# A change to a kernel

A Trainium2 kernel in raw Bass. Each change is traced through the code before it is run; then its result is given, and at the end why.

## The inputs

From the reference program:

~~~python
D_MODEL = 1024
BATCH = 1
SEQ = 512
DEPTH = 2
DEC_BATCH = 8
DEC_SEQ = 4
PAST_LEN = 4096
PAGE_SIZE = 128
D_MIX = 2 * D_MODEL
D_CONV = D_MIX // 2
D_SSD = D_MIX - D_CONV
SSD_HEAD_DIM = 64
SSD_HEADS = D_SSD // SSD_HEAD_DIM
SSD_GROUPS = 2
SSD_HEADS_PER_GROUP = SSD_HEADS // SSD_GROUPS
SSD_STATE = 128
SSD_CONV = 4
SSD_CHUNK = 128
SHORT_CONV = 3
D_XBC = D_SSD + 2 * SSD_GROUPS * SSD_STATE
D_IN_PROJ = 3 * D_CONV + D_SSD + D_XBC + SSD_HEADS
D_FF = 2816
N_EXPERTS = 8
TOP_K = 2
D_FF_EXPERT = D_FF // TOP_K
N_DENSE = (DEPTH + 1) // 2
N_MOE = DEPTH // 2
EPS = 1e-6
kernel_name = 'hymba_style_shortconv_ssd_hybrid_step'
~~~

The reference program's inputs, by name, type and shape:

~~~text
x_prompt: float32 [1, 512, 1024]
x_sample: float32 [8, 4, 1024]
c_prompt: float32 [1, 1024]
c_sample: float32 [8, 1024]
state_conva: float32 [2, 8, 2, 1024]
state_convb: float32 [2, 8, 3, 1536]
state_ssm: float32 [2, 8, 16, 64, 128]
ada_w: float32 [2, 1024, 6144]
ada_b: float32 [2, 6144]
norm_pre_mix: float32 [2, 1024]
norm_post_mix: float32 [2, 1024]
norm_pre_ffn: float32 [2, 1024]
norm_post_ffn: float32 [2, 1024]
w_in: float32 [2, 1024, 5648]
w_out: float32 [2, 2048, 1024]
conva_w: float32 [2, 3, 1024]
convb_w: float32 [2, 4, 1536]
convb_b: float32 [2, 1536]
dt_bias: float32 [2, 16]
a_log: float32 [2, 16]
d_skip: float32 [2, 16]
ssd_norm: float32 [2, 1024]
ffd_w_gate: float32 [1, 1024, 2816]
ffd_w_up: float32 [1, 1024, 2816]
ffd_w_down: float32 [1, 2816, 1024]
moe_router: float32 [1, 1024, 8]
moe_w_gate: float32 [1, 8, 1024, 1408]
moe_w_up: float32 [1, 8, 1024, 1408]
moe_w_down: float32 [1, 8, 1408, 1024]
~~~

## The kernel

This version passes the check below. Parts that the changes do not touch are left out, as marked.

~~~python
from contextlib import ExitStack
import numpy as np
import concourse.bass as bass
from concourse import mybir
ALU = mybir.AluOpType
ACT = mybir.ActivationFunctionType
F32 = mybir.dt.float32
F32R = mybir.dt.float32r
AX_X = mybir.AxisListType.X
P = 128
D = 1024
KT = D // P
# ... lines 13 to 15 left out
T = SEQ + NS
HALF = T // 2
DEPTH = 2
HEADS, HD, NST = 16, 64, 128
# ... lines 20 to 22 left out
CH = 128
NCH = SEQ // CH
XBC = 12
FT = 11
NE = 8
NEXP = (2, NE)
CAP = 256
CAPT = CAP // P
MAXU = (2 * T + NE * (CAP - 1)) // CAP
SLAB = KT * P
SLABMAX = FT * P
# ... lines 34 to 37 left out
MOD_AT = {(0, "pre_mix"): (4, 5), (0, "cum"): (6,), (0, "gate"): (7,), (0, "post_mix"): (8, 9), (0, "pre_ffn"): (10, 11),
# ... lines 39 to 48 left out
CONST, NCONST = columns(("tri", P), ("ident", P), ("ones", 1), ("tri_seq", NS), ("same_seq", NS), ("in_seq", NB),
                        ("eps", 1), ("before", NE * NE))
N_XBC, N_MIX, N_GU, N_DOWN = XBC, 4 * KT, 2 * FT, KT
EP = (N_GU + N_DOWN) // 2
LAYER_PAIRS = (N_XBC + N_MIX + 2 * KT) // 2 + NEXP[0] * EP
class Tally:
    def __init__(self, sem, engine):
        self.sem, self.engine, self.base, self.n = sem, engine, 0, 0
    def step(self, ins):
        ins.then_inc(self.sem, 1)
        self.n += 1
    def settle(self):
        self.engine.wait_ge(self.sem, self.base + self.n)
    def enter(self, i, each):
        outer = (self.base, self.n, each)
        self.base, self.n = self.base + self.n + i * each, 0
        return outer
    def leave(self, outer, times):
        base, n, each = outer
        assert self.n == each, (self.n, each)
        self.base, self.n = base, n + times * each
def hybrid_decoder(nc, xT, cT, pack, const, count, w_router, s_conva, s_convb, s_ssm, w_ada, w_xbc, w_mix, w_out, w_gu0, w_dn0, w_gu1,
                   w_dn1, yT, o_ap, o_bp, o_sp, o_as, o_bs, o_ss):
    x_spill = nc.dram_tensor("x_spill", [P, KT * T], F32).ap()
    w_gu, w_dn = (w_gu0, w_gu1), (w_dn0, w_dn1)
    with ExitStack() as ctx:
        def sb(name, shape, dt=F32, where=ctx):
            return where.enter_context(nc.sbuf_tensor(name, shape, dt))
        def sem(name):
            return ctx.enter_context(nc.semaphore(name))
# ... lines 79 to 91 stand in the diff
        h_hi = sb("h_hi", [P, KT, T], F32R)
        h_lo = sb("h_lo", [P, KT, T], F32R)
        xreg = sb("xreg", [P, KT * T])
        wreg = sb("wreg", [P, 6480])
        with ExitStack() as mixer:
# ... lines 97 to 100 left out
        with ExitStack() as experts:
            hid_hi = sb("hid_hi", [P, FT, T], F32R, experts)
            hid_lo = sb("hid_lo", [P, FT, T], F32R, experts)
            f = sb("f", [P, KT, T], F32, experts)
        with ExitStack() as routed:
            htok_hi = sb("htok_hi", [P, NCH + 1, D], F32R, routed)
            htok_lo = sb("htok_lo", [P, NCH + 1, D], F32R, routed)
            G = sb("G", [P, NCH + 1, CAP], F32R, routed)
            Gt = sb("Gt", [P, CAPT, T], F32R, routed)
            hidu_hi = sb("hidu_hi", [P, FT, CAP], F32R, routed)
            hidu_lo = sb("hidu_lo", [P, FT, CAP], F32R, routed)
            place = sb("place", [P, NCH + 1, NE], F32, routed)
            before_c = sb("before_c", [P, NCH + 2, NE], F32, routed)
            n_units = sb("n_units", [P, NE], F32, routed)
            end_unit = sb("end_unit", [P, NE], F32, routed)
            is_expert = sb("is_expert", [P, MAXU + 1, NE], F32, routed)
            of_unit = sb("of_unit", [P, MAXU + 1], F32, routed)
            first_of = sb("first_of", [P, MAXU + 1], F32, routed)
            own8 = sb("own8", [P, NCH + 1, NE], F32, routed)
            own_place = sb("own_place", [P, NCH + 1], F32, routed)
# ... lines 121 to 127 stand in the diff
            return cst[:, a:b]
        def prm(layer, name):
            a, b = PACK[name]
            return par[:, layer, a:b]
        def view(buf, at, *shape):
            v = buf[:, at:at + int(np.prod(shape))]
            if len(shape) == 2:
                v = v.rearrange("p (a b) -> p a b", a=shape[0])
            if len(shape) == 3:
                v = v.rearrange("p (a b c) -> p a b c", a=shape[0], b=shape[1])
            return v
# ... lines 139 to 142 left out
        def over(v, n):
            return v.unsqueeze(len(v.shape)).broadcast_to([*v.shape, n])
        ident, tri, ones = con("ident"), con("tri"), con("ones").to_broadcast([P, P])
# ... lines 146 to 151 left out
        S = view(xreg, 2048, GROUPS, GH * HD)
# ... lines 153 to 156 left out
        x_st = [raw[:, j // 2, SLAB + CH * (j % 2):SLAB + CH * (j % 2 + 1)] for j in range(GT)]
        B_st = raw[:, 0, SLAB + 2 * CH:SLAB + 3 * CH]
        dA_st = raw[:, 1, SLAB + 2 * CH:SLAB + 2 * CH + GH]
# ... lines 160 to 163 left out
        S0 = view(wreg, 0, GROUPS, GH * HD)
        xe_s = view(wreg, 1024, D)
        Bt_s = view(wreg, 2048, 2 * NST)
        Bm = view(wreg, 2304, 2 * NST)
        ecum_s = view(wreg, 2560, HEADS, NS)
        yo_s = view(wreg, 3072, KT, NS)
        yd_s = view(wreg, 3328, KT, NS)
        ub = view(wreg, 3584, 3 + T)
        acc = view(wreg, 4131, T)
        gc_s = view(wreg, 4675, T)
        ya_f = view(wreg, 5219, T)
        dt_t = view(wreg, 5763, 5, HEADS)
        dA = view(wreg, 5843, 5, HEADS)
        cum = view(wreg, 5923, 5, HEADS)
        wend = view(wreg, 6003, 5, HEADS)
        dec = view(wreg, 6083, NCH, HEADS)
        dec_s = view(wreg, 6147, NB, HEADS)
        dA_s = view(wreg, 6275, NB, HEADS)
        nap = view(wreg, 6403, KT, 2)
        nbp = view(wreg, 6419, XBC, 3)
        expA = view(wreg, 6455, HEADS)
        sp_x = view(wreg, 4131, 5, HEADS)
        sp_e = view(wreg, 4211, 5, HEADS)
        sp_t = view(wreg, 4291, 5, HEADS)
        sp_l = view(wreg, 4371, 5, HEADS)
        sp_r = view(wreg, 4451, 5, HEADS)
        yb_t = (acc, ub[:, 0:T])
        rg = (gc_s, ya_f)
        sq = view(wreg, 0, KT, T)
        rstd = view(wreg, KT * T, T)
        ta = view(wreg, KT * T + T, T)
        tb = view(wreg, KT * T + 2 * T, T)
        smp = view(wreg, KT * T + 3 * T, KT, NS)
        f_routed = sq
# ... lines 198 to 203 stand in the diff
        pm = view(wreg, 1064, 5)
        rank = view(wreg, 1072, 5, NE)
        cmp = view(wreg, 1152, NE, NE)
        cmq = view(wreg, 1216, NE, NE)
# ... lines 208 to 213 stand in the diff
        taken = [sem("taken0"), sem("taken1")]
        ada_landed = [sem("ada_landed0"), sem("ada_landed1")]
        ada_used = sem("ada_used")
        ada_out = sem("ada_out")
        cond_ready = sem("cond_ready")
        sq_ready, stat_done, rstd_ready = sem("sq_ready"), sem("stat_done"), sem("rstd_ready")
        smp_ready, t_ready, hhi_ready, h_ready = sem("smp_ready"), sem("t_ready"), sem("hhi_ready"), sem("h_ready")
        x_ready = sem("x_ready")
        act_steps, dve_steps = sem("act_steps"), sem("dve_steps")
# ... lines 223 to 237 left out
        hidhi_ready, hid_ready = sem("hidhi_ready"), sem("hid_ready")
        logits_done, router_x, router_e, comb_ready = (sem("logits_done"), sem("router_x"), sem("router_e"),
                                                       sem("comb_ready"))
# ... lines 241 to 247 stand in the diff
        yehi_ready, ye_ready, scattered = sem("yehi_ready"), sem("ye_ready"), sem("scattered")
        f_added, units_over = sem("f_added"), sem("units_over")
        FIRST, USES = [], []
        pair = 0
        for L in range(DEPTH):
            FIRST.append({"xbc": pair, "mix": pair + N_XBC // 2, "outA": pair + (N_XBC + N_MIX) // 2,
                          "outB": pair + (N_XBC + N_MIX + KT) // 2, "exp": pair + (N_XBC + N_MIX) // 2 + KT})
# ... lines 255 to 260 left out
        def mod_bank(place, n):
            return {"cum": 6, "gate": 4, "post_ffn": 4 + n % 2}.get(place, 6 + n % 2)
        def sums(idx):
# ... lines 264 to 269 stand in the diff
            sp.dma_start(cst[:, :], const).then_inc(params_in, 16)
            sp.dma_start(par[:, :, :].rearrange("p l n -> p (l n)"), pack).then_inc(params_in, 16)
            sp.dma_start(router[:, :], w_router).then_inc(params_in, 16)
            sp.dma_start(xreg[:, :], xT).then_inc(x_in, 16)
            def load_pair(m, src, cols):
                for s in range(2):
                    sp.wait_ge(lo_split, m * 2 + s + 1)
                    sp.dma_start(raw[:, s, 0:cols], src(s)).then_inc(raw_landed[s], 16)
            for L in range(DEPTH):
                first = FIRST[L]
                with sp.Fori(0, N_XBC // 2) as i:
                    load_pair(i + first["xbc"], lambda s: w_xbc[L, i * 2 + s], SLAB)
                with sp.Fori(0, N_MIX // 2) as i:
                    load_pair(i + first["mix"], lambda s: w_mix[L, i * 2 + s], SLAB)
                with sp.Fori(0, KT) as i:
                    load_pair(i + first["outA"], lambda s: w_out[L, i * 2 + s], SLAB)
                def expert(u, e):
                    with sp.Fori(0, FT) as j:
                        load_pair(u * EP + j + first["exp"], lambda s: w_gu[L][e, j * 2 + s], SLAB)
                    with sp.Fori(0, N_DOWN // 2) as j:
                        load_pair(u * EP + j + (FT + first["exp"]), lambda s: w_dn[L][e, j * 2 + s], SLABMAX)
                if L == 0:
                    with sp.Fori(0, NEXP[0]) as e:
                        expert(e, e)
                else:
# ... lines 295 to 301 stand in the diff
        @block.gpsimd
        def _(pool):
            def ada_load(n):
                for q in range(4):
                    pool.wait_ge(ada_used, n * 4 + (q + 1))
                    pool.dma_start(adaw[:, q % 2, :], w_ada[n, q]).then_inc(ada_landed[q % 2], 16)
# ... lines 308 to 312 left out
            for L in range(DEPTH):
# ... lines 314 to 327 left out
                with pool.Fori(0, KT) as i:
                    pool.wait_ge(chunk_pe, i + (KT * L + 1))
                    for j in range(GT):
                        nc.gpsimd.tensor_copy(x_st[j], mix[:, (i % 2) * GT + j, bass.ds((i // 2) * CH, CH)])
                    nc.gpsimd.tensor_copy(B_st, mix[:, i % 2 + B0, bass.ds((i // 2) * CH, CH)])
                    nc.gpsimd.tensor_copy(dA_st, dA[:, i // 2, bass.ds((i % 2) * GH, GH)]).then_inc(staged, 1)
                    pool.wait_ge(chunk_act, i * 2 + (1 + 2 * KT * L))
                    nc.gpsimd.tensor_tensor(Ce, Ce, mix[:, i % 2 + C0, bass.ds((i // 2) * CH, CH)].unsqueeze(
                        1).broadcast_to([P, GH, CH]), ALU.mult).then_inc(chunk_Ce, 1)
# ... lines 337 to 342 left out
                ada_loads(L, "gate")
# ... lines 344 to 355 left out
                pool.dma_start(z.rearrange("p k t -> p (k t)"), x_spill if L else xT).then_inc(x_back, 16)
                ada_loads(L, "post_mix")
                ada_loads(L, "pre_ffn")
# ... lines 359 to 365 stand in the diff
                ada_loads(L, "post_ffn")
# ... lines 367 to 378 stand in the diff
                st.settle()
                nc.scalar.activation(to, to, ACT.Exp, scale=-0.5).then_inc(rstd_ready, 1)
            def modulate(L, nth, shift):
                act.wait_ge(smp_ready, 2 * L + nth + 1)
                nc.scalar.copy(h_hi[:, :, SEQ:T], smp).then_inc(hhi_ready, 1)
                base = (2 * L + nth) * KT
                outer = None
                with act.Fori(0, KT) as k:
                    outer = st.enter(k, 1)
# ... lines 388 to 390 left out
                    st.settle()
                    nc.scalar.copy(h_hi[:, k, 0:SEQ], sq[:, k, 0:SEQ]).then_inc(hhi_ready, 1)
                st.leave(outer, KT)
            act.wait_ge(params_in, 64)
            nc.scalar.activation(cond[:, :, :], cond[:, :, :], ACT.Silu).then_inc(cond_ready, 1)
            for s in range(2):
                hi(0, s, SLAB)
            act.wait_ge(x_in, 16)
            for L in range(DEPTH):
                first = FIRST[L]
# ... lines 401 to 406 left out
                act.wait_ge(dt_x, 2 * L + 1)
                st.step(nc.scalar.activation(expA, prm(L, "a_log"), ACT.Exp))
                st.settle()
# ... lines 410 to 415 stand in the diff
                        used(i + first["xbc"], s)
                        act.wait_ge(conv_done, t + (1 + (XBC + KT) * L))
                        nc.scalar.copy(halves(ub[:, 3:3 + T]), bank(s)).then_inc(taken[s], 1)
                        hi(i + (first["xbc"] + 1), s, SLAB)
                        act.wait_ge(conv_done, t + (2 + (XBC + KT) * L))
                        nc.scalar.activation(mix[:, t, :], acc, ACT.Silu).then_inc(xbc_ready, 1)
# ... lines 422 to 430 left out
                with act.Fori(0, KT) as i:
                    mA, mB = i * 2 + first["mix"], i * 2 + (first["mix"] + 1)
                    used(mA, 0)
                    nc.scalar.copy(halves(gc_s), bank(0)).then_inc(taken[0], 1)
                    hi(mB, 0, SLAB)
# ... lines 436 to 439 left out
                    used(mA, 1)
                    hi(mB, 1, SLAB)
                    act.wait_ge(taken[0], mB + 2)
                    nc.scalar.copy(ya_hi[:, i, :], ya_f).then_inc(yahi_ready, 1)
                    hi(mB + 1, 0, SLAB)
                    used(mB, 1)
# ... lines 446 to 451 stand in the diff
                    act.wait_ge(gy_ready, k + (KT * L + 1))
                    nc.scalar.activation(mix[:, k + XBC, :], mix[:, k, :], ACT.Square).then_inc(sq_ready, 1)
                for g in range(GROUPS):
                    make_rstd(NORMS * L + GATE + g, D // GROUPS, rg[g])
                act.wait_ge(state_out, 16 * (L + 1))
                with act.Fori(0, KT // 2) as i:
                    for s in range(2):
                        used(i + first["outA"], s)
                        nc.scalar.copy(halves(x[:, i * 2 + s, :]), bank(s)).then_inc(taken[s], 1)
                        hi(i + (first["outA"] + 1), s, SLAB)
                        act.wait_ge(ybf_ready, i * 2 + (s + 1 + KT * L))
                        nc.scalar.copy(h_hi[:, i * 2 + s, :], yb_t[s]).then_inc(ybhi_ready, 1)
# ... lines 464 to 467 left out
                def second_half(i, ahead):
                    for s in range(2):
                        used(i + first["outB"], s)
                        if ahead:
                            hi(i + (first["outB"] + 1), s, SLAB)
                        act.wait_ge(taken[s], i + (first["outB"] + 2))
# ... lines 474 to 480 left out
                    nc.scalar.activation(sq[:, k, :], x[:, k, :], ACT.Square).then_inc(sq_ready, 1)
                make_rstd(NORMS * L + PRE_FFN, D, rstd)
                modulate(L, 1, 3 * KT)
# ... lines 484 to 501 stand in the diff
                        with act.Fori(0, N_DOWN // 2 - 1) as j:
                            for s in range(2):
                                used(m0 + FT + j, s)
                                hi(m0 + FT + 1 + j, s, SLABMAX)
# ... lines 506 to 511 stand in the diff
                        for part, to in enumerate((htok_hi, htok_lo)):
                            act.wait_ge(tok_turned, 2 * c + part + 1)
                            nc.scalar.copy(to[0:rows, c, :].rearrange("p (a b) -> p a b", a=2),
                                           ps[0:rows, 2 * part:2 * part + 2, :]).then_inc(tok_taken, 1)
                    act.wait_ge(table_ready, 1)
                    n = act.value_load(units[0:1, 0:1], min_val=1, max_val=MAXU)
                    def ye_upper(u, k, s):
                        act.wait_ge(y_turned, u * KT + (k + 1))
                        nc.scalar.activation(ye_hi[:, s, :].rearrange("p (c f) -> p c f", c=CAPT)[:, 0, :],
                                             ps[:, 2 * s + 1, 0:P], ACT.Copy, scale=cj[:, 0:1])
# ... lines 522 to 528 stand in the diff
                            nc.scalar.copy(hu_hi[:, 2 * q:2 * q + 2, :],
# ... lines 530 to 556 stand in the diff
                for k in range(KT):
                    if L == 0:
                        act.wait_ge(taken[k % 2], first["exp"] + EP * NEXP[0] - (N_DOWN // 2) + k // 2 + 2)
                        nc.scalar.activation(sq[:, k, :], f[:, k, :], ACT.Square).then_inc(sq_ready, 1)
                    else:
                        nc.scalar.activation(f[:, k, :], f_routed[:, k, :], ACT.Square).then_inc(sq_ready, 1)
                make_rstd(NORMS * L + POST_FFN, D, rstd)
        @block.vector
# ... lines 565 to 573 stand in the diff
            def link(ins):
                st.step(ins)
                st.settle()
            def coefficients(L, gain, which, one):
# ... lines 578 to 585 left out
            def times_rstd_samples(src):
                link(v.tensor_tensor(smp, src[:, :, SEQ:T], rstd[:, SEQ:T].unsqueeze(1).broadcast_to([P, KT, NS]),
                                     ALU.mult))
                link(v.tensor_tensor(by_seq(smp), by_seq(smp), over(coef[:, :, 1:NM], TS), ALU.mult))
            def modulate(L, nth, idx, gain, shift, scale):
# ... lines 591 to 601 left out
                link(v.tensor_tensor(h_lo[:, :, SEQ:T], smp, h_hi[:, :, SEQ:T].bitcast(F32), ALU.subtract))
                with dve.Fori(0, KT) as k:
                    dve.wait_ge(hhi_ready, k + (base * (KT + 1) + 2))
                    v.tensor_tensor(h_lo[:, k, 0:SEQ], sq[:, k, 0:SEQ], h_hi[:, k, 0:SEQ].bitcast(F32), ALU.subtract
                                    ).then_inc(h_ready, 1)
            def residual(L, idx, gain, gate, src, old, scaled):
                coefficients(L, gain, gate, False)
                dve.wait_ge(rstd_ready, NORMS * L + idx + 1)
                times_rstd_samples(src)
                link(v.tensor_tensor(x[:, :, SEQ:T], smp, old[:, :, SEQ:T], ALU.add))
                with dve.Fori(0, KT) as k:
                    outer = st.enter(k, 1)
                    link(v.tensor_tensor(scaled[:, k, 0:SEQ], src[:, k, 0:SEQ], rstd[:, 0:SEQ], ALU.mult))
                    v.scalar_tensor_tensor(x[:, k, 0:SEQ], scaled[:, k, 0:SEQ], coef[:, k, 0:1], old[:, k, 0:SEQ],
                                           ALU.mult, ALU.add).then_inc(x_ready, 1)
                st.leave(outer, KT)
            def convolve(weights, taps, i, windows, tails, bias, before):
# ... lines 619 to 623 left out
                st.settle()
                for j in range(taps):
                    w = weights[:, bass.ds(i + j * n, 1)]
# ... lines 627 to 630 left out
                    else:
                        st.settle()
# ... lines 633 to 638 left out
            dve.sem_inc(lo_split, PRIME)
# ... lines 640 to 647 left out
            def ada_take(L, n, g, b):
                dve.wait_ge(ada_used, n * 4 + (4 + PRIME))
# ... lines 650 to 654 left out
                v.tensor_tensor(mod[:, L, bass.ds(g * 4, 4), :], modT[:, :, 0:NM],
                                over(prm(L, "ada_b")[:, bass.ds(g * 4, 4)], NM), ALU.add).then_inc(ada_out, 1)
# ... lines 657 to 660 left out
            with dve.Fori(0, 4) as n:
                outer = st.enter(n, 4)
                ada_take(0, n, n, 6)
            st.leave(outer, 4)
            for L in range(DEPTH):
                first = FIRST[L]
# ... lines 667 to 694 left out
                v.tensor_tensor(dA_s[0:NS], dA[0:NS, NCH:NCH + 1, :].broadcast_to([NS, NB, HEADS]),
                                over(con("in_seq")[0:NS], HEADS), ALU.mult).then_inc(dA_ready, 1)
                dve.wait_ge(windows_in, 32 * (L + 1))
                with dve.Fori(0, N_XBC // 2) as i:
                    outer = st.enter(i, 2 * 9)
                    for s in range(2):
                        t = i * 2 + s
                        dve.wait_ge(taken[s], i + (first["xbc"] + 2))
# ... lines 703 to 739 left out
                with dve.Fori(0, KT) as i:
                    outer = st.enter(i, 7 + 7 + 2 + 2 + 3)
# ... lines 742 to 759 left out
                    v.tensor_tensor(E, E, cbm.unsqueeze(1).broadcast_to([P, GH, CH]), ALU.mult).then_inc(chunk_G, 1)
# ... lines 761 to 815 left out
                for s in range(2):
                    dve.wait_ge(taken[s], first["outB"] + 1)
                def second_half(i, ahead):
                    for s in range(2):
# ... lines 820 to 822 left out
                        if ahead:
                            lo(i + (first["outB"] + 1), s, SLAB)
# ... lines 825 to 832 left out
                if L:
# ... lines 834 to 839 left out
                    v.tensor_tensor(pr, pr, over(pm, NE), ALU.subtract).then_inc(router_x, 1)
# ... lines 841 to 843 left out
                    link(v.tensor_tensor(pr, pr, over(pm, NE), ALU.mult))
                    before = con("before").rearrange("p (e j) -> p e j", e=NE)
                    with dve.Fori(0, NCH + 1) as c:
                        outer = st.enter(c, 5)
                        other = pr[:, bass.ds(c, 1), :].broadcast_to([P, NE, NE])
                        own = pr[:, c, :].unsqueeze(2).broadcast_to([P, NE, NE])
# ... lines 850 to 854 left out
                    st.leave(outer, NCH + 1)
# ... lines 856 to 859 left out
                    link(v.tensor_tensor(comb[:, :, :], comb[:, :, :], over(pm, NE), ALU.mult))
                    v.tensor_scalar(rank, rank, 1.0, None, ALU.mult).then_inc(chosen, 1)
                    dve.wait_ge(chosen, 1)
                    dve.wait_ge(iota_in, 16)
# ... lines 864 to 868 left out
                    for c in range(NCH + 1):
                        link(v.tensor_tensor(before_c[:, c + 1, :], before_c[:, c, :],
                                             ps[:, 7, 128 + NE * c:128 + NE * (c + 1)], ALU.add))
                    total = before_c[:, NCH + 1, :]
                    link(v.tensor_scalar(n_units[:, :], total, 0.0, None, ALU.is_gt))
                    for c in range(1, -(-T // CAP)):
                        link(v.tensor_scalar(end_unit[:, :], total, float(c * CAP), None, ALU.is_gt))
                        link(v.tensor_tensor(n_units[:, :], n_units[:, :], end_unit[:, :], ALU.add))
                    link(v.tensor_tensor(cmp, before, n_units[:, :].unsqueeze(1).broadcast_to([P, NE, NE]), ALU.mult))
                    link(v.tensor_reduce(end_unit[:, :], cmp, axis=AX_X, op=ALU.add))
                    link(v.tensor_scalar(own8[:, 0, :], end_unit[:, :], float(CAP), None, ALU.mult))
                    link(v.tensor_tensor(before_c[:, 0:NCH + 1, :], before_c[:, 0:NCH + 1, :],
                                         own8[:, 0:1, :].broadcast_to([P, NCH + 1, NE]), ALU.add))
# ... lines 882 to 885 left out
                    link(v.tensor_tensor(is_expert[:, :, :], end_unit[:, :].unsqueeze(1).broadcast_to([P, MAXU + 1, NE]),
                                         over(iota[:, 0:MAXU + 1], NE), ALU.is_gt))
                    link(v.tensor_reduce(of_unit[:, :], is_expert[:, :, :], axis=AX_X, op=ALU.add))
                    link(v.tensor_scalar(of_unit[:, :], of_unit[:, :], -1.0, float(NE), ALU.mult, ALU.add))
                    link(v.tensor_tensor(is_expert[:, :, :], over(of_unit[:, :], NE),
                                         iota[:, 0:NE].unsqueeze(1).broadcast_to([P, MAXU + 1, NE]), ALU.is_equal))
                    link(v.tensor_scalar(first_of[:, :], iota[:, 0:MAXU + 1], -float(CAP), None, ALU.mult))
                    st.step(v.tensor_copy(units[:, 0:1], end_unit[:, NE - 1:NE]))
                    v.tensor_copy(units[:, 1:MAXU + 2], of_unit[:, :]).then_inc(table_ready, 1)
# ... lines 895 to 911 stand in the diff
                        m0, tiles = e * EP + first["exp"], e * FT
                        with dve.Fori(0, FT - 1) as j:
                            gate_up(m0, tiles, j, SLAB, halves(ta), halves(tb), bank(1), hid_hi, hid_lo)
                        gate_up(m0, tiles, FT - 1, SLABMAX, halves(ta), halves(tb), bank(1), hid_hi, hid_lo)
                        def down(j, cols):
                            for s in range(2):
                                dve.wait_ge(hid_ready, tiles + (FT + 1))
                                used(m0 + FT + j, s)
                                f_k = halves(f[:, j * 2 + s, :])
                                v.tensor_tensor(f_k, f_k, bank(s), ALU.add).then_inc(taken[s], 1)
                                lo(m0 + FT + 1 + j, s, cols)
                            ada_take(1, e * (N_DOWN // 2) + j + NG // 2, e * (N_DOWN // 2) + j, 6)
                        with dve.Fori(0, N_DOWN // 2 - 1) as j:
                            outer = st.enter(j, 4)
                            down(j, SLABMAX)
                        st.leave(outer, N_DOWN // 2 - 1)
                        down(N_DOWN // 2 - 1, SLAB)
                    st.leave(outer2, NEXP[0])
                    residual(L, POST_FFN, "post_ffn", 5, f[:, :, :], x, sq)
                else:
                    ut = Tally(unit_steps, dve)
                    def make_places(u):
                        for src, to in ((comb, own_comb), (place, own_place)):
                            ut.step(v.tensor_tensor(own8[:, :, :], src[:, :, :],
                                                    is_expert[:, bass.ds(u, 1), :].broadcast_to([P, NCH + 1, NE]),
                                                    ALU.mult))
                            ut.settle()
                            ut.step(v.tensor_reduce(to[:, :], own8[:, :, :], axis=AX_X, op=ALU.add))
                            ut.settle()
# ... lines 941 to 947 stand in the diff
                        for c in range(CAPT):
                            ins = v.scalar_tensor_tensor(ye_lo[:, s, c * P:(c + 1) * P], ps[:, 2 * s + 1, c * P:(c + 1) * P],
                                                         cj[:, c:c + 1], ye_hi[:, s, c * P:(c + 1) * P].bitcast(F32),
                                                         ALU.mult, ALU.subtract)
                        ins.then_inc(ye_ready, 1)
                    def add(u, k, s):
                        dve.wait_ge(scattered, u * KT + (k + 1))
                        dve.wait_ge(f_added, u * KT + PRIME)
                        f_k = halves(f_routed[:, k, :])
                        v.tensor_tensor(f_k, f_k, ps[:, 4 + 2 * s:6 + 2 * s, 0:HALF], ALU.add).then_inc(f_added, 1)
                    dve.sem_inc(f_added, PRIME)
                    make_places(0)
                    dve.wait_ge(table_ready, 1)
                    n = dve.value_load(units[0:1, 0:1], min_val=1, max_val=MAXU)
                    with dve.Fori(0, n) as u:
                        outer = ut.enter(u, 5)
                        m0, tiles = u * EP + first["exp"], (u + NEXP[0]) * FT
                        for q in range(KT // 2):
                            dve.wait_ge(lo_gathered, u * (KT // 2) + (q + 1))
# ... lines 967 to 994 stand in the diff
                    v.memset(own8[:, :, :], 0.0).then_inc(units_over, 1)
                    dve.wait_ge(units_over, 1)
                    residual(L, POST_FFN, "post_ffn", 5, f_routed, x, f[:, :, :])
                ada_takes(L, "post_ffn")
        @block.tensor
        def _(pe):
            mm = nc.tensor.matmul
            def slab(m, s, kt, a_hi, a_lo):
                pe.wait_ge(lo_split, m * 2 + (s + 1 + PRIME))
                pe.wait_ge(taken[s], m + 1)
                n = 0
                for k in range(kt):
                    for w, a in ((whi, a_hi), (whi, a_lo), (wlo, a_hi)):
# ... lines 1008 to 1012 left out
            def ada_group(n, b, strict=True):
                pe.wait_ge(ada_out, n + (1 if strict else 0))
                for q in range(4):
                    pe.wait_ge(ada_landed[q % 2], n * 32 + (16 * (q // 2) + 16))
                    for k in range(2):
                        ins = mm(ps[0:32, b, :], cond[:, 2 * q + k, :], adaw[:, q % 2, 512 * k:512 * (k + 1)],
# ... lines 1019 to 1023 left out
            def sums_of(L, idx, src, ks, base):
                to = sums(idx)
                for n, k in enumerate(ks):
                    pe.wait_ge(sq_ready, 5 * KT * L + base + n + 1)
                    for half in range(2):
                        ins = mm(to[:, half, :], ones, src(k)[:, half * HALF:(half + 1) * HALF], start=(n == 0),
                                 stop=(n == len(ks) - 1))
                ins.then_inc(stat_done, 1)
            def by_token(to, n, weights):
                for c in range(NCH + 1):
                    rows = CH if c < NCH else NS
                    for part in range(2):
                        h = (h_hi, h_lo)[part]
                        for k in range(KT):
                            ins = mm(to[0:rows, n * c:n * (c + 1)], h[:, k, c * CH:c * CH + rows].bitcast(F32),
# ... lines 1039 to 1041 left out
            pe.sem_inc(slabs_used, PRIME)
            pe.sem_inc(ada_used, PRIME)
# ... lines 1044 to 1047 left out
            for L in range(DEPTH):
                first = FIRST[L]
# ... lines 1050 to 1055 left out
                with pe.Fori(0, N_XBC // 2) as i:
                    for s in range(2):
                        slab(i + first["xbc"], s, KT, h_hi, h_lo)
# ... lines 1059 to 1062 left out
                mm(ps[0:NS, 7, 128:144], con("tri_seq")[0:NS], dA[0:NS, NCH, :], start=True, stop=True)
                mm(ps[0:NS, 7, 144:160], con("same_seq")[0:NS], dA[0:NS, NCH, :], start=True, stop=True)
# ... lines 1065 to 1090 left out
                with pe.Fori(0, NCH) as c:
                    for g in range(GROUPS):
# ... lines 1093 to 1114 left out
                        for h in range(GH):
                            a = HD * (h % 2)
                            to = ps[a:a + HD, 7, (h // 2) * CH:(h // 2 + 1) * CH]
# ... lines 1118 to 1128 left out
                ada_groups(L, "gate")
# ... lines 1130 to 1146 left out
                if L == 0:
                    with pe.Fori(0, NEXP[0]) as e:
                        m0 = e * EP + first["exp"]
# ... lines 1150 to 1152 left out
                        with pe.Fori(0, N_DOWN // 2) as j:
                            for s in range(2):
                                pe.wait_ge(hid_ready, e * FT + (FT + 1))
# ... lines 1156 to 1161 left out
                by_token(ps[:, 7, :], NE, router).then_inc(logits_done, 1)
# ... lines 1163 to 1181 left out
                def unit_slab(m, s, kt, a_hi, a_lo):
                    pe.wait_ge(lo_split, m * 2 + (s + 1 + PRIME))
# ... lines 1184 to 1191 left out
                with pe.Fori(0, n_of) as u:
                    m0 = u * EP + first["exp"]
                    pe.wait_ge(G_ready, u + 1)
# ... lines 1195 to 1198 left out
                    ins.then_inc(G_turned, 1)
                    for q in range(KT // 2):
                        for part, (tok, gathered, gone) in enumerate(((htok_hi, hi_gathered, hi_taken),
                                                                      (htok_lo, lo_gathered, lo_taken))):
                            if q < 2:
                                pe.wait_ge(f_added, u * KT + PRIME)
# ... lines 1205 to 1228 left out
                    def turn(j, s):
                        pe.wait_ge(taken[s], m0 + FT + j + 2)
# ... lines 1231 to 1245 left out
                    def down(j, s):
                        pe.wait_ge(hid_ready, (u + (NEXP[0] + 1)) * FT + 1)
                        unit_slab(m0 + FT + j, s, FT, hidu_hi, hidu_lo)
# ... lines 1249 to 1262 left out
def kernel(**inputs):
# ... lines 1264 to 1266 left out
    def tiles(w):
# ... lines 1268 to 1279 left out
    for L in range(DEPTH):
        cols = [by_feature(a["ada_b"][L]), by_feature(a["norm_pre_mix"][L]), by_feature(a["norm_post_mix"][L]),
# ... lines 1282 to 1294 left out
    count = np.ascontiguousarray(np.broadcast_to(np.arange(CAP, dtype=np.float32), (P, CAP)))
# ... lines 1296 to 1298 left out
    def gate_up(wg, wu):
        g, u = tiles(wg), tiles(wu)
        return np.stack([g, u], 2).reshape(g.shape[0], -1, P, D)
# ... lines 1302 to 1325 left out
        "w_dn1": tiles(a["moe_w_down"][0]),
# ... lines 1327 to 1346 left out
~~~

## The check

Each version is built for the chip and then run in the instruction-level simulator with its race detector on. The run must end, and the outputs must be finite and agree with the reference within bounds. A version can fail by a data race, a semaphore race, a deadlock, NaN or inf, wrong values, a read of memory that it has not written, or a refusal by the build. The simulator fills memory that was never written with NaN and refuses most reads of bytes that still belong to an earlier tile.

## Change 1, to the kernel above

~~~diff
--- before.py
+++ after.py
@@ -79,13 +79,16 @@
         raw = sb("raw", [P, 2, SLABMAX])
         whi = sb("whi", [P, 2, SLABMAX], F32R)
         wlo = sb("wlo", [P, 2, SLABMAX], F32R)
-        adaw = sb("adaw", [P, 2, SLAB])
+        with ExitStack() as conditioning:
+            adaw = sb("adaw", [P, 2, SLAB], F32, conditioning)
+        raw_b0 = sb("raw_b0", [P, 2 * SLAB])
         cst = sb("cst", [P, NCONST])
         par = sb("par", [P, DEPTH, NPACK])
         cond = sb("cond", [P, KT, 32])
         modT = sb("modT", [P, 4, 32])
         router = sb("router", [P, KT * NE])
         mod = sb("mod", [P, DEPTH, MODS, NM])
+        warm = sb("warm", [P, 1])
         coef = sb("coef", [P, KT, NM])
         comb = sb("comb", [P, 5, NE])
         usb = sb("usb", [P, XBC, NB, 3 + TS])
@@ -121,7 +124,7 @@
             own_comb = sb("own_comb", [P, NCH + 1], F32, routed)
             cj = sb("cj", [P, CAPT], F32, routed)
             units = sb("units", [P, MAXU + 2], mybir.dt.int32, routed)
-            iota = sb("iota", [P, CAP], F32, routed)
+            raw_b1 = sb("raw_b1", [P, SLABMAX], F32, routed)
         ps = ctx.enter_context(nc.psum_tensor("ps", [P, 8, 512], F32))
         def con(name):
             a, b = CONST[name]
@@ -198,6 +201,7 @@
         ta_u = view(wreg, KT * T, CAP)
         tb_u = view(wreg, KT * T + CAP, CAP)
         yu = view(wreg, KT * T + 2 * CAP, 2, CAP)
+        iota = view(wreg, KT * T + 4 * CAP, CAP)
         hu_hi, hu_lo = h_hi[:, :, 0:CAP], h_lo[:, :, 0:CAP]
         ye_hi, ye_lo = h_hi[:, 0:2, HALF:HALF + CAP], h_lo[:, 0:2, HALF:HALF + CAP]
         pr = view(wreg, 1024, 5, NE)
@@ -208,6 +212,7 @@
         PRIME = 2
         params_in, x_in = sem("params_in"), sem("x_in")
         raw_landed = [sem("raw_landed0"), sem("raw_landed1")]
+        raw_landed_b = [sem("raw_landed_b0"), sem("raw_landed_b1")]
         hi_split = sem("hi_split")
         lo_split = sem("lo_split")
         slabs_used = sem("slabs_used")
@@ -241,7 +246,8 @@
         y_out, staged, units_free = sem("y_out"), sem("staged"), sem("units_free")
         iota_in, chosen, counted, table_ready = sem("iota_in"), sem("chosen"), sem("counted"), sem("table_ready")
         tok_turned, tok_taken = sem("tok_turned"), sem("tok_taken")
-        unit_steps, G_ready, G_turned, Gt_ready = sem("unit_steps"), sem("G_ready"), sem("G_turned"), sem("Gt_ready")
+        unit_steps, act_unit_steps = sem("unit_steps"), sem("act_unit_steps")
+        G_ready, G_turned, Gt_ready = sem("G_ready"), sem("G_turned"), sem("Gt_ready")
         hi_gathered, lo_gathered = sem("hi_gathered"), sem("lo_gathered")
         hi_taken, lo_taken = sem("hi_taken"), sem("lo_taken")
         cj_done, cj_ready, y_turned = sem("cj_done"), sem("cj_ready"), sem("y_turned")
@@ -264,6 +270,10 @@
             b = 4 + 2 * (idx % 2)
             return ps[:, b:b + 2, 0:HALF]
         block = ctx.enter_context(nc.Block())
+        def unit_raw(u, odd, i, s):
+            if odd:
+                return (raw_b0, raw_b1)[s][:, 0:SLABMAX], raw_landed_b[s], u * (16 * (EP // 2)) + (i * 16 + 16)
+            return raw[:, s, :], raw_landed[s], u * (16 * (EP - EP // 2)) + (i * 16 + (FIRST[1]["exp"] * 16 + 16))
         @block.sync
         def _(sp):
             sp.dma_start(cond[:, :, :].rearrange("p k b -> p (k b)"), cT).then_inc(params_in, 16)
@@ -295,7 +305,20 @@
                     sp.wait_ge(table_ready, 1)
                     n = sp.value_load(units[0:1, 0:1], min_val=1, max_val=MAXU)
                     with sp.Fori(0, n) as u:
-                        expert(u, sp.value_load(units[0:1, bass.ds(u + 1, 1)], min_val=0, max_val=NE - 1))
+                        e = sp.value_load(units[0:1, bass.ds(u + 1, 1)], min_val=0, max_val=NE - 1)
+                        m0 = u * EP + first["exp"]
+                        def load_for_unit(m, odd, i, src, cols, back=2):
+                            for s in range(2):
+                                to, landed, _ = unit_raw(u, odd, i, s)
+                                sp.wait_ge(lo_split, m * 2 + (s + 1 + PRIME - 2 * back))
+                                sp.dma_start(to[:, 0:cols], src(s)).then_inc(landed, 16)
+                        load_for_unit(m0, 0, 0, lambda s: w_gu1[e, s], SLAB, 1)
+                        with sp.Fori(0, FT // 2) as i:
+                            load_for_unit(m0 + i * 2 + 1, 1, i, lambda s: w_gu1[e, i * 4 + (2 + s)], SLAB)
+                            load_for_unit(m0 + i * 2 + 2, 0, i + 1, lambda s: w_gu1[e, i * 4 + (4 + s)], SLAB)
+                        for j in range(N_DOWN // 2):
+                            load_for_unit(m0 + FT + j, (FT + j) % 2, (FT + j) // 2, lambda s: w_dn1[e, j * 2 + s],
+                                          SLABMAX)
             sp.wait_ge(x_ready, DEPTH * 2 * KT)
             sp.dma_start(yT, xreg[:, :]).then_inc(y_out, 16)
             sp.wait_ge(y_out, 16)
@@ -359,7 +382,7 @@
                 pool.wait_ge(windows_out, 64 * (L + 1))
                 if L:
                     pool.wait_ge(x_ready, (2 * L + 1) * KT)
-                    pool.dma_start(iota[:, :], count).then_inc(iota_in, 16)
+                    pool.dma_start(iota, count).then_inc(iota_in, 16)
                 if L == 0:
                     with pool.Fori(0, N_DOWN) as n:
                         ada_load(n + NG // 2)
@@ -367,12 +390,16 @@
         @block.scalar
         def _(act):
             st = Tally(act_steps, act)
-            def hi(m, s, cols):
-                act.wait_ge(raw_landed[s], m * 16 + 16)
+            def hi(m, s, cols, where=None):
+                src, landed, value = where or (raw[:, s, :], raw_landed[s], m * 16 + 16)
+                act.wait_ge(landed, value)
                 act.wait_ge(slabs_used, m * 2 + (s + 1))
-                nc.scalar.copy(whi[:, s, 0:cols], raw[:, s, 0:cols]).then_inc(hi_split, 1)
+                nc.scalar.copy(whi[:, s, 0:cols], src[:, 0:cols]).then_inc(hi_split, 1)
             def used(m, s):
                 act.wait_ge(slabs_used, m * 2 + (s + 1 + PRIME))
+            def load_silu():
+                st.step(nc.scalar.activation(warm[:, :], con("eps"), ACT.Silu))
+                st.settle()
             def make_rstd(idx, n, to):
                 act.wait_ge(stat_done, idx + 1)
                 st.step(nc.scalar.activation(halves(to), sums(idx % NORMS), ACT.Ln, scale=1.0 / n, bias=con("eps")))
@@ -410,6 +437,7 @@
                 nc.scalar.activation(sp_e, sp_e, ACT.Exp).then_inc(dt_e, 1)
                 act.wait_ge(dt_x, 2 * L + 2)
                 nc.scalar.activation(sp_l, sp_t, ACT.Ln).then_inc(dt_e, 1)
+                load_silu()
                 with act.Fori(0, N_XBC // 2) as i:
                     for s in range(2):
                         t = i * 2 + s
@@ -446,6 +474,7 @@
                     nc.scalar.copy(halves(mix[:, i + XBC, :]), bank(1)).then_inc(taken[1], 1)
                     hi(mB + 1, 1, SLAB)
                 act.wait_ge(taken[1], first["outA"] + 1)
+                load_silu()
                 with act.Fori(0, KT) as k:
                     nc.scalar.activation(mix[:, k + XBC, :], mix[:, k + XBC, :], ACT.Silu).then_inc(gz_ready, 1)
                 with act.Fori(0, KT) as k:
@@ -484,18 +513,22 @@
                 if L:
                     act.wait_ge(router_x, 1)
                     nc.scalar.activation(pr, pr, ACT.Exp).then_inc(router_e, 1)
-                def gate_up(m0, j, cols, ta, tb, gate, hid):
+                def gate_up(m0, j, cols, ta, tb, gate, hid, where=lambda s: None):
                     m = m0 + j
+                    hi(m + 1, 0, cols, where(0))
                     used(m, 0)
                     nc.scalar.activation(ta, gate, ACT.Silu).then_inc(taken[0], 1)
-                    hi(m + 1, 0, cols)
-                    used(m, 1)
-                    hi(m + 1, 1, cols)
+                    if cols == SLAB:
+                        hi(m + 1, 1, cols, where(1))
                     act.wait_ge(taken[1], m + 2)
                     nc.scalar.copy(hid[:, j, :], tb).then_inc(hidhi_ready, 1)
+                    if cols != SLAB:
+                        hi(m + 1, 1, cols, where(1))
                 if L == 0:
                     with act.Fori(0, NEXP[0]) as e:
+                        outer = st.enter(e, 1)
                         m0 = e * EP + first["exp"]
+                        load_silu()
                         with act.Fori(0, FT - 1) as j:
                             gate_up(m0, j, SLAB, halves(ta), tb, bank(0), hid_hi)
                         gate_up(m0, FT - 1, SLABMAX, halves(ta), tb, bank(0), hid_hi)
@@ -506,6 +539,7 @@
                         for s in range(2):
                             used(m0 + (EP - 1), s)
                             hi(m0 + EP, s, SLAB)
+                    st.leave(outer, NEXP[0])
                 else:
                     for c in range(NCH + 1):
                         rows = CH if c < NCH else NS
@@ -522,7 +556,9 @@
                         nc.scalar.activation(ye_hi[:, s, :].rearrange("p (c f) -> p c f", c=CAPT)[:, 1, :],
                                              ps[:, 2 * s + 1, P:2 * P], ACT.Copy, scale=cj[:, 1:2]
                                              ).then_inc(yehi_ready, 1)
+                    ut = Tally(act_unit_steps, act)
                     with act.Fori(0, n) as u:
+                        ut.enter(u, 1)
                         m0 = u * EP + first["exp"]
                         for q in range(KT // 2):
                             act.wait_ge(hi_gathered, u * (KT // 2) + (q + 1))
@@ -530,27 +566,30 @@
                                            ps[:, 4 + q % 2, :].rearrange("p (k t) -> p k t", k=2)
                                            ).then_inc(hi_taken, 1)
                             if q < 2:
-                                hi(m0, q, SLAB)
+                                hi(m0, q, SLAB, unit_raw(u, 0, 0, q))
                         act.wait_ge(G_turned, u + 1)
                         for c in range(CAPT):
                             nc.scalar.copy(Gt[:, c, 0:SEQ], ps[:, 2 * c + 1, :]).then_inc(Gt_ready, 1)
-                        with act.Fori(0, FT - 1) as j:
-                            gate_up(m0, j, SLAB, ta_u, tb_u, ps[:, 0, 0:CAP], hidu_hi)
-                        gate_up(m0, FT - 1, SLABMAX, ta_u, tb_u, ps[:, 0, 0:CAP], hidu_hi)
+                        ut.step(nc.scalar.activation(warm[:, :], con("eps"), ACT.Silu))
+                        ut.settle()
+                        with act.Fori(0, FT // 2) as i:
+                            for odd in range(2):
+                                gate_up(m0, i * 2 + odd, SLAB, ta_u, tb_u, ps[:, 0, 0:CAP], hidu_hi,
+                                        lambda s: unit_raw(u, 1 - odd, i + odd, s))
+                        gate_up(m0, FT - 1, SLABMAX, ta_u, tb_u, ps[:, 0, 0:CAP], hidu_hi,
+                                lambda s: unit_raw(u, 1, FT // 2, s))
                         def down(j, head, ahead):
                             for s in range(2):
                                 m = m0 + FT + j
                                 used(m, s)
                                 nc.scalar.copy(yu[:, s, :], ps[:, 2 * s, 0:CAP]).then_inc(taken[s], 1)
                                 if ahead:
-                                    hi(m + 1, s, SLABMAX)
+                                    hi(m + 1, s, SLABMAX, unit_raw(u, (FT + j + 1) % 2, (FT + j + 1) // 2, s))
                                 if s or not head:
                                     ye_upper(u, j * 2 + s - 1, 1 - s)
                         act.wait_ge(cj_ready, u + 1)
-                        down(0, True, True)
-                        with act.Fori(1, N_DOWN // 2 - 1) as j:
-                            down(j, False, True)
-                        down(N_DOWN // 2 - 1, False, False)
+                        for j in range(N_DOWN // 2):
+                            down(j, j == 0, j < N_DOWN // 2 - 1)
                         ye_upper(u, KT - 1, 1)
                 if L:
                     act.wait_ge(units_over, 1)
@@ -565,9 +604,10 @@
         def _(dve):
             st = Tally(dve_steps, dve)
             v = nc.vector
-            def lo(m, s, cols):
+            def lo(m, s, cols, where=None):
                 dve.wait_ge(hi_split, m * 2 + (s + 1))
-                v.tensor_tensor(wlo[:, s, 0:cols], raw[:, s, 0:cols], whi[:, s, 0:cols].bitcast(F32), ALU.subtract
+                src = where[0] if where else raw[:, s, :]
+                v.tensor_tensor(wlo[:, s, 0:cols], src[:, 0:cols], whi[:, s, 0:cols].bitcast(F32), ALU.subtract
                                 ).then_inc(lo_split, 1)
             def used(m, s):
                 dve.wait_ge(slabs_used, m * 2 + (s + 1 + PRIME))
@@ -895,17 +935,20 @@
                     link(v.memset(f_routed, 0.0))
                 else:
                     link(v.memset(f[:, :, :], 0.0))
-                def gate_up(m0, tiles, j, cols, ta, tb, up, hi_of, lo_of):
+                def gate_up(m0, tiles, j, cols, ta, tb, up, hi_of, lo_of, where=lambda s: None):
                     m = m0 + j
+                    lo(m + 1, 0, cols, where(0))
                     dve.wait_ge(taken[0], m + 2)
-                    lo(m + 1, 0, cols)
                     used(m, 1)
                     dve.wait_ge(hid_ready, tiles + j + 1)
                     v.tensor_tensor(tb, up, ta, ALU.mult).then_inc(taken[1], 1)
-                    lo(m + 1, 1, cols)
+                    if cols == SLAB:
+                        lo(m + 1, 1, cols, where(1))
                     dve.wait_ge(hidhi_ready, tiles + j + 1)
                     v.tensor_tensor(lo_of[:, j, :], tb if len(tb.shape) == 2 else tb.rearrange("p a b -> p (a b)"),
                                     hi_of[:, j, :].bitcast(F32), ALU.subtract).then_inc(hid_ready, 1)
+                    if cols != SLAB:
+                        lo(m + 1, 1, cols, where(1))
                 if L == 0:
                     with dve.Fori(0, NEXP[0]) as e:
                         outer2 = st.enter(e, 4 * N_DOWN // 2)
@@ -941,7 +984,7 @@
                         ut.step(v.tensor_scalar(own_place[:, :], own_place[:, :], first_of[:, bass.ds(u, 1)], None,
                                                 ALU.add))
                         ut.settle()
-                        v.tensor_tensor(G[:, :, :], iota[:, :].unsqueeze(1).broadcast_to([P, NCH + 1, CAP]),
+                        v.tensor_tensor(G[:, :, :], iota.unsqueeze(1).broadcast_to([P, NCH + 1, CAP]),
                                         over(own_place[:, :], CAP), ALU.is_equal).then_inc(G_ready, 1)
                     def ye_rest(u, k, s):
                         dve.wait_ge(yehi_ready, u * KT + (k + 1))
@@ -967,28 +1010,29 @@
                             v.tensor_copy(hu_lo[:, 2 * q:2 * q + 2, :],
                                           ps[:, 6 + q % 2, :].rearrange("p (k t) -> p k t", k=2)).then_inc(lo_taken, 1)
                             if q < 2:
-                                lo(m0, q, SLAB)
+                                lo(m0, q, SLAB, unit_raw(u, 0, 0, q))
                         dve.wait_ge(cj_done, u + 1)
                         v.tensor_copy(Gt[:, :, SEQ:T], ps[:, 6, 0:CAPT * NS].rearrange("p (c t) -> p c t", c=CAPT))
                         v.tensor_copy(cj[:, :], ps[:, 6, 128:128 + CAPT]).then_inc(cj_ready, 1)
-                        with dve.Fori(0, FT - 1) as j:
-                            gate_up(m0, tiles, j, SLAB, ta_u, tb_u, ps[:, 2, 0:CAP], hidu_hi, hidu_lo)
-                        gate_up(m0, tiles, FT - 1, SLABMAX, ta_u, tb_u, ps[:, 2, 0:CAP], hidu_hi, hidu_lo)
+                        with dve.Fori(0, FT // 2) as i:
+                            for odd in range(2):
+                                gate_up(m0, tiles, i * 2 + odd, SLAB, ta_u, tb_u, ps[:, 2, 0:CAP], hidu_hi, hidu_lo,
+                                        lambda s: unit_raw(u, 1 - odd, i + odd, s))
+                        gate_up(m0, tiles, FT - 1, SLABMAX, ta_u, tb_u, ps[:, 2, 0:CAP], hidu_hi, hidu_lo,
+                                lambda s: unit_raw(u, 1, FT // 2, s))
                         dve.wait_ge(G_ready, u + 1)
                         make_places(u + 1)
                         def down(j, head, ahead):
                             for s in range(2):
                                 if ahead:
-                                    lo(m0 + FT + 1 + j, s, SLABMAX)
+                                    lo(m0 + FT + 1 + j, s, SLABMAX, unit_raw(u, (FT + j + 1) % 2, (FT + j + 1) // 2, s))
                                 if s or not head:
                                     ye_rest(u, j * 2 + s - 1, 1 - s)
                                 if not head:
                                     add(u, j * 2 + s - 2, s)
                         dve.wait_ge(cj_ready, u + 1)
-                        down(0, True, True)
-                        with dve.Fori(1, N_DOWN // 2 - 1) as j:
-                            down(j, False, True)
-                        down(N_DOWN // 2 - 1, False, False)
+                        for j in range(N_DOWN // 2):
+                            down(j, j == 0, j < N_DOWN // 2 - 1)
                         ye_rest(u, KT - 1, 1)
                         for s in range(2):
                             add(u, KT - 2 + s, s)
~~~

### Trace

1. Hunks in order.
   - `adaw` goes into a stack `conditioning` that closes at once. `raw_b0` [P, 2048] and `warm` [P, 1] are new.
   - `raw_b1` [P, 1408] replaces the routed tensor `iota`.
   - `iota` becomes a view of `wreg` at KT*T + 4*CAP.
   - New semaphores are `raw_landed_b` (two) and `act_unit_steps`. `unit_raw` picks the buffer, semaphore and value.
   - SP gets a routed-unit loader with alternating buffers.
   - The pool's iota DMA targets the view.
   - `hi` takes `where`, and `load_silu` is added at three places plus one in the unit loop.
   - ACT `gate_up` is reordered and its down loop unrolled.
   - DVE `lo`, `gate_up` and the down loop change in the same way.

2. Space, in bytes per partition, with T=544, NS=32, NB=8, NM=9.
   - Permanent: three slab buffers 33792, `raw_b0` 8192, `cst` 394*4=1576, `cond` 1024, `modT` 512, `router` 256, `mod` 3456, `warm` 4, `coef` 288, `comb` 160, `usb` 2688, `h_hi`/`h_lo` 34816, `xreg` 17408, `wreg` 25920. Sum 130092.
   - Routed: `htok` pair 40960, `G` 5120, `Gt` 4352, `hidu` pair 22528, small tensors with MAXU=12 about 1200, `raw_b1` 5632. Sum 79792.
   - Total 209884 plus `par`, against about 208 KiB. That leaves about 2,900 for `par`, which is about 360 columns per layer.
   - The widths of PACK are left out. The named fields (48 ada_b, 32 norms, 24+48 conv weights, biases and a few head vectors) come to roughly 220 columns, 1760 bytes, without the 128 columns of `w_dt`. It fits; no printed line contradicts this.
   - The mixer stack starts only 4 bytes later, apart from any padding.

3. Can `raw_b0` be overwritten while PE still reads `adaw`? Both are 8192 bytes in the same place. SP loads `raw_b0` only after `sp.wait_ge(table_ready, 1)` in layer 1. DVE raises table_ready after the pre_ffn work, and each `ada_take` waits `ada_used >= n*4 + (4 + PRIME)`, so the PE reads of each taken group are over. Layer 1's post_ffn gate (groups 10, 11) must be in `mod` before the last `residual`, while `ada_takes(L, "post_ffn")` stands after it, so no useful layer-1 load belongs there. The last table line of MOD_AT is left out; the printed consumers point to safety.

4. Does `raw_b1` land on live mixer bytes? It starts near routed offset 74160, past the experts stack (65280). The pool waits `windows_out` and `x_ready >= 24` before the iota DMA. DVE waits `iota_in` before table_ready, and ACT has waited `state_out`. SP's DMA comes after all of these. Closed.

5. `iota` spans wreg 5376..5631. `yu` is 4352+512=4864..5375, so they abut. `ta`/`tb` (4896..5983) overlap it, but the printed users are the layer-0 experts. `ya_f` (5219..5762) is mixer data, finished when x_ready reaches 24. `rstd` ends at 4895, `smp` starts at 5984, and `f_routed` ends at 4351. The last `make_places(u + 1)` reads it intact. It is written by DMA under the new name before `iota_in` is waited on.

6. Loader counts. `lo(m,s)` leaves lo_split at 2+2m+s+1. With back=2 the wait is 2m+s-1, which means lo(m-2,s) has finished. With back=1 it is 2m+s+1, meaning lo(m-1,s).
   - EP=15. Index 0 uses `raw`, whose last content was index 14 of the previous unit or the outB slab: back=1 is exact.
   - Index 1 uses `raw_b`, last held by index 13, which is m-3; waiting for lo(m-2) covers it.
   - Index 2 waits for lo of index 0, the same buffer. Indices 11, 12, 13, 14 have parities 1, 0, 1, 0 and their predecessors are m-2.
   `lo` waits on `hi_split`, so ACT's read is over as well.

7. Landing values. Odd slabs per unit: 1,3,...,13 = 7 = EP//2. Even: 8 = EP - EP//2. Index 1 gives i=0, value u*112+16; index 11 gives i=5, u*112+96; index 13 gives u*112+112. Even index 14 gives i=7, u*128+F*16+128. The next unit's index 0 is F*16+16+(u+1)*128: consistent. The Trainium skill's DMA page warns that two DMAs in flight on one semaphore can fill each other's count; here the next DMA on each semaphore waits for `lo` of the previous one, which has waited for its full 16.

8. Sources. Pair j=2i+1 reads `i*4 + (2 + s)`, pair 2i+2 reads `i*4 + (4 + s)`, and i=4 ends at 20, 21 of 22. Down pairs read j*2+s with SLABMAX. Consumers: `gate_up` at 2i+odd converts index 2i+odd+1 through `unit_raw(u, 1-odd, i+odd, s)`: trip 0 gives (odd,0),(even,1); trip 4 gives (odd,4),(even,5). Then FT-1 uses (1,5). Down j uses (0,6),(1,6),(0,7). All match SP. 1408 columns fit in `raw_b0`'s 2048.

9. Does the reordered `gate_up` hang? ACT: hi(m+1,0) waits slabs_used 2m+3, the same number as used(m,0). It then does Silu, hi(m+1,1) on slab (m,1), and waits for taken[1]. DVE: lo(m+1,0), taken[0], used(m,1), multiply raising taken[1], then lo(m+1,1). PE's slab(m,1) needs the earlier lo(m,1) and an earlier taken[1]. SP's load of (m+1,1) needs lo(m,1) in layer 0, or lo(m-1,1) in a unit. No edge points back. For SLABMAX, both engines put the second half after the hid handoff; `hidhi_ready` is raised before ACT waits for the slab, so it runs.

10. Does the dropped `used(m, 1)` on ACT expose anything? ACT reads only `tb`, after `taken[1] >= m + 2`. Its write of `whi[:, 1]` still waits slabs_used 2m+4. `ta` is rewritten only after the previous taken[1] wait. DVE still has `used(m, 1)` before it reads the up bank. hi_split and lo_split keep order (m+1,0),(m+1,1).

11. Tallies. Layer 0: `st.enter(e, 1)`, one `load_silu`, `leave` asserts 1==1. Unit loop: base u, one step, wait u+1. `warm` is written and settled each time, its input `con("eps")` landed under `params_in >= 64`, and its value is finite. Unrolled downs cover 0 (head) and 1, 2 (ahead), with 3 last, as before; DVE's five `ut` steps stay in `make_places`.

12. No fault follows from the printed lines. The riskiest access is SP's first DMA into `raw_b0` over `adaw`, closed by `table_ready` behind the `ada_used` waits. Next come the near-limit SBUF sum and unseen users of the `iota` bytes. The forecast is a pass.

Verdict before the run: it passes the check (chance of passing: 86 in 100).

### Result

The version passed the check.

## Why change 1 passed

A near version failed with a data race:

~~~text
RaceCondition: Single-core race (core 0)
READ(wreg) without proper synchronization with prior op WRITE(wreg) which is Activation instruction #352, but this READ is only synchronized with Activation instructions through #351.
Prior Instruction I-1670 : ACT Activation wait:S[stat_done]>=6 out=[dt.float32@wreg_set+4352:[[6480, 128], [1, 544]]] in=[dt.float32@ps_set+3072:[[4096, 128], [512, 2], [1, 272]], dt.float32@cst_set+329:[[394, 128], [1, 1]], 0.0009765625, 0] func=ActivationFunctionType.Ln  update:S[act_steps]++1
[cut]
~~~

From that version to this one:

~~~diff
--- before.py
+++ after.py
@@ -527,4 +527,5 @@
                 if L == 0:
                     with act.Fori(0, NEXP[0]) as e:
+                        outer = st.enter(e, 1)
                         m0 = e * EP + first["exp"]
                         load_silu()
@@ -539,4 +540,5 @@
                             used(m0 + (EP - 1), s)
                             hi(m0 + EP, s, SLAB)
+                    st.leave(outer, NEXP[0])
                 else:
                     for c in range(NCH + 1):
~~~

The added `load_silu()` in layer 0's expert loop steps the `act_steps` tally. Its body is built once but runs `NEXP[0]` = 2 times. The place that could most easily break is the host count after that loop. `outer = st.enter(e, 1)` makes the wait inside depend on `e`, and `st.leave(outer, NEXP[0])` adds `times * each` = 2 to the count, after `assert self.n == each`.

The near version lacks exactly these two lines. `then_inc` fires twice while `self.n` grows by 1, so every later `settle` waits for one less than it should. In `make_rstd` the `settle` between Ln and Exp is then met before the Ln ends. The message fits. The prior write is an `ACT.Ln` at wreg+4352, which is `KT * T`, the start of `rstd`. It waits `stat_done` >= 6, and the scale 0.0009765625 is 1/1024. The read is synchronised through #351, one short of #352. The reader is cut from the message; it is likely the Exp of the post_ffn `make_rstd` in layer 0.

The rule comes from the code (`Tally`): a step inside a runtime loop must be counted once per trip. The message confirms it. The unit loop uses its own `ut` with `ut.enter(u, 1)`; nothing settles on it after the loop, so it needs no `leave`.

On a chip. No chip run of this version is shown, and a pass in the simulator leaves that open.

The trace in hindsight. The forecast was right. Step 11 decided it: one step per trip, "`leave` asserts 1==1", and u+1 in the unit loop. It did not follow the count into the later `make_rstd`, where the near version broke, and step 12 ranked `raw_b0` over `adaw` first instead. 

The recounted numbers hold: 130092 + 79792 = 209884 bytes, `iota` at 5376 to 5631, 7 odd and 8 even slabs per unit, lo_split wait 2m+s-1, slabs_used 2m+3. Step 2's "roughly 220 columns" for PACK and step 3's group placement rested on left-out lines. For the build and the simulator the result settles that the space fits and that neither the `adaw` nor the `iota` reuse races.

To carry over. When a change adds a counted step inside a runtime loop, check that the host-side count advances by trips times steps after the loop, and follow it to the next wait outside, since a count that is short makes that wait pass early.
